# A change to a kernel

A Trainium2 kernel in Tile for eight cores. Each change is traced through the code before it is run; then its result is given, and at the end why.

## The inputs

From the reference program:

~~~python
D_MODEL = 1024
BATCH = 1
SEQ = 512
DEPTH = 2
N_META = 16
C_CONV = D_MODEL
CONV_K = 31
HEAD_DIM = 64
N_HEADS = D_MODEL // (2 * HEAD_DIM)
V_DIM = 2 * HEAD_DIM
Q_W = N_HEADS * 2 * HEAD_DIM
K_W = N_HEADS * 2 * HEAD_DIM
V_W = N_HEADS * V_DIM
GATE_W = 2 * D_MODEL
N_IN = 2 * C_CONV + Q_W + K_W + V_W + GATE_W
SPLITS = (2 * C_CONV, 2 * C_CONV + Q_W, 2 * C_CONV + Q_W + K_W, 2 * C_CONV + Q_W + K_W + V_W)
D_FF = 4 * D_MODEL
ROPE_THETA = 10000.0
BLOCK_Q = 128
NORM_EPS = 1e-6
SUBLN_EPS = 1e-5
kernel_name = 'hybrid_conformer_conv_diff_attn_gated'
_drawn_inputs = setup_float32
def setup_float32(seed: int = 0) -> dict:
    key = jax.random.key(0)
    ks = jax.random.split(key, 20)
    f32 = jnp.float32
    nrm = lambda k, shape, s: jax.random.normal(k, shape, f32) * s
    return {
        'x': nrm(ks[0], (BATCH, SEQ, D_MODEL), 1.0),
        'meta_tokens': nrm(ks[1], (N_META, D_MODEL), 1.0),
        'norm_mix': 1.0 + nrm(ks[2], (DEPTH, D_MODEL), 0.02),
        'w_in': nrm(ks[3], (DEPTH, D_MODEL, N_IN), D_MODEL ** -0.5),
        'b_glu': nrm(ks[4], (DEPTH, 2 * C_CONV), 0.02),
        'conv_w': nrm(ks[5], (DEPTH, CONV_K, C_CONV), CONV_K ** -0.5),
        'conv_b': nrm(ks[6], (DEPTH, C_CONV), 0.02),
        'conv_ln_g': 1.0 + nrm(ks[7], (DEPTH, C_CONV), 0.02),
        'conv_ln_b': nrm(ks[8], (DEPTH, C_CONV), 0.02),
        'w_pw': nrm(ks[9], (DEPTH, C_CONV, D_MODEL), C_CONV ** -0.5),
        'b_pw': nrm(ks[10], (DEPTH, D_MODEL), 0.02),
        'q_norm': 1.0 + nrm(ks[11], (DEPTH, HEAD_DIM), 0.02),
        'k_norm': 1.0 + nrm(ks[12], (DEPTH, HEAD_DIM), 0.02),
        'lambdas': nrm(ks[13], (DEPTH, 4, HEAD_DIM), 0.1),
        'subln': 1.0 + nrm(ks[14], (DEPTH, V_DIM), 0.02),
        'w_o': nrm(ks[15], (DEPTH, D_MODEL, D_MODEL), D_MODEL ** -0.5),
        'norm_mlp': 1.0 + nrm(ks[16], (DEPTH, D_MODEL), 0.02),
        'w_up': nrm(ks[17], (DEPTH, D_MODEL, D_FF), D_MODEL ** -0.5),
        'w_down': nrm(ks[18], (DEPTH, D_FF, D_MODEL), 0.5 * D_FF ** -0.5),
    }
def setup_float32(seed=0):
    import zlib
    import numpy as np
    out = dict(_drawn_inputs(seed))
    spreads = {}
    factors = {'norm_mix': 2.897,
     'b_glu': 5.955,
     'conv_b': 3.32,
     'conv_ln_g': 5.775,
     'conv_ln_b': 6.531,
     'b_pw': 3.861,
     'q_norm': 5.998,
     'k_norm': 7.381,
     'subln': 5.524,
     'norm_mlp': 3.897}
    for name, (base, spread) in spreads.items():
        noise = np.random.default_rng([zlib.crc32(name.encode()), seed]).standard_normal(out[name].shape)
        drawn = base * np.exp(spread * noise) if base else spread * noise
        out[name] = __import__('jax').numpy.asarray(drawn.astype(out[name].dtype))
    for name, factor in factors.items():
        out[name] = (out[name] * factor).astype(out[name].dtype)
    return out
def setup_inputs():
    return {k: jnp.asarray(v).astype(jnp.bfloat16) for k, v in setup_float32(0).items()}
~~~

## The kernel

This version passes the check below. Parts that the changes do not touch are left out, as marked.

~~~python
import math
import re
import ml_dtypes
import numpy as np
import concourse.bass as bass
from concourse import mybir
BF = mybir.dt.bfloat16
F32 = mybir.dt.float32
FR = mybir.dt.float32r
AF = mybir.ActivationFunctionType
OP = mybir.AluOpType
AX = mybir.AxisListType
ALL = ("core_a", "core_b", "hbm")
GROUPS = [list(range(8))]
DEPTH = 2
# ... lines 16 to 22 stand in the diff
BPC = NB // NCH
TAPS = 31
EPS = 1e-6
# ... lines 26 to 34 stand in the diff
        "meta_tokens": (None, ALL),
        "norm_mix": (None, ALL),
# ... lines 37 to 44 left out
        "w_up": (None, None, ALL),
        "w_down": (None, ALL, None),
# ... lines 47 to 49 left out
def _constants():
# ... lines 51 to 56 left out
    rot = np.zeros((128, 128), np.float32)
    rot[partner, p] = 1.0
# ... lines 59 to 79 left out
    f[1:16:2, 128:256] = 1.0 / D
    pf = np.concatenate([rot, f, cs.reshape(128, 2 * TOK)], axis=1)
    return _bf(pk), pf
def kernel(tc, ins, outs):
# ... lines 84 to 94 left out
    with (
        tc.sbuf_pool(name="const", bufs=1) as cp,
# ... lines 97 to 103 stand in the diff
        state, marks = {"idle": 0}, {}
# ... lines 105 to 112 left out
            return warm(pacc.tile([128, 512], F32, name="acc", tag="acc"), lambda t: t[:, 0:128])
        def pair():
            return warm(ppair.tile([128, 2, 512], F32, name="pair"), lambda t: t[:, 0, 0:128])
# ... lines 116 to 133 left out
        SEC_ORDER = [1, 0, 3, 2, 4, 5, 6]
        win = [wp.tile([128, 7, 8, 128], BF, name=f"win{l}") for l in range(DEPTH)]
        wpw = [wp.tile([128, 8, 128], BF, name=f"wpw{l}") for l in range(DEPTH)]
        wo = [wp.tile([128, 8, 128], BF, name=f"wo{l}") for l in range(DEPTH)]
        wup = [wp.tile([128, 8, 512], BF, name=f"wup{l}") for l in range(DEPTH)]
        wdn = [wp.tile([128, 4, 1024], BF, name=f"wdn{l}") for l in range(DEPTH)]
        def load_win(l, secs, ref=None):
            src = ins["w_in"][l].rearrange("(k p) (s c) -> p s k c", p=128, s=7)
            for s in secs:
                d = nc.sync.dma_start(out=win[l][:, s], in_=src[:, s, :, bass.ds(off, 128)])
                if ref is not None:
                    after(d, ref)
        def load_sq(l, ref):
            for t, n in ((wpw, "w_pw"), (wo, "w_o")):
                after(nc.sync.dma_start(out=t[l][:], in_=ins[n][l].rearrange("(k p) c -> p k c", p=128)), ref)
        def load_ff(l, t, n, ref, parts=(0, 1)):
            src = ins[n][l].rearrange("(k p) c -> p k c", p=128)
            step = src.shape[1] // 2
            for u in parts:
                ks = slice(u * step, u * step + step)
                after(nc.sync.dma_start(out=t[l][:, ks, :], in_=src[:, ks, :]), ref)
# ... lines 155 to 158 left out
        colg = cp.tile([128, 4], F32, name="colg")
# ... lines 160 to 204 left out
        def col(n, l, i=0):
# ... lines 206 to 208 left out
            if n == "b_glu":
                return colg[:, 2 * l + i : 2 * l + i + 1]
            return cols[:, base + l : base + l + 1]
        subg = cp.tile([128, DEPTH], F32, name="subg")
        nlam = cp.tile([128, DEPTH], F32, name="nlam")
        def column_consts():
# ... lines 215 to 218 left out
        def glu_consts():
# ... lines 220 to 222 left out
            nc.vector.tensor_copy(out=colg[:], in_=vps[:, 0:4])
        def lambda_consts():
            lam_init = [0.8 - 0.6 * math.exp(-0.3 * l) for l in range(DEPTH)]
            for l in range(DEPTH):
# ... lines 227 to 233 stand in the diff
            nc.vector.reduce_sum(out=lsum[:], in_=lprod[:], axis=AX.X)
            lex = cp.tile([128, DEPTH, 2], F32, name="lex")
# ... lines 236 to 239 left out
            for l in range(DEPTH):
                nc.vector.tensor_scalar(
                    out=nlam[:, l : l + 1], in0=nlam[:, l : l + 1], scalar1=-lam_init[l], scalar2=None, op0=OP.add
# ... lines 243 to 249 stand in the diff
                in1=taps[:, 0:4].unsqueeze(1).unsqueeze(3).to_broadcast([32, 4, 4, 32]),
                op=OP.mult,
            )
            yield
            ps = acc()
            for j in range(4):
                nc.tensor.matmul(
                    ps[:, 8 * j : 8 * j + 8],
                    lt[:, j].rearrange("p t c -> p (t c)"),
                    taps[:, 4:12],
                    start=True,
                    stop=True,
                )
            yield
            w = cp.tile([128, 4, 8, 32], BF, name=f"wcv{l}")
            nc.vector.tensor_tensor(
                out=w[:],
                in0=ps[:, 0:32].rearrange("p (j m) -> p j m", j=4).unsqueeze(3).to_broadcast([128, 4, 8, 32]),
                in1=eye32.unsqueeze(1).unsqueeze(1).to_broadcast([128, 4, 8, 32]),
                op=OP.mult,
            )
            wcv.append(w)
        def xb(n, shape, dt=BF):
            return xp.tile(shape, dt, name=n)
        C = range(NCH)
        def per_chunk(n, shape, dt=BF):
# ... lines 276 to 297 left out
        with tc.collective(replica_groups=GROUPS, shared_outs=shared, sems=n_sends) as cc:
# ... lines 299 to 306 left out
            rep = [sp.tile([128, 4, 28 + TOK], BF, name="rep")] * DEPTH
# ... lines 308 to 312 left out
            def norm_send(l, c, gname, dst, lo=False):
                hs = h[:, sl(c)]
                hb = wk.tile([128, NT], BF, name="hb", tag="b1", bufs=NB1)
                marks["hb", l, c] = nc.scalar.activation(out=hb[:], in_=hs, func=AF.Copy, scale=col(gname, l))
                send(dst[:], hb[:], repeat="R p f -> S p R f")
                yield
                sq = wk.tile([128, NT], BF, name="hsq", tag="b1", bufs=NB1)
                nc.scalar.activation(out=sq[:], in_=hs, func=AF.Square)
                state["sq", c] = sq
                if lo:
                    state["hb", c] = hb
            def low_send(c):
                hl = wk.tile([128, NT], BF, name="hl", tag="b1", bufs=NB1)
                nc.vector.scalar_tensor_tensor(
                    out=hl[:], in0=h[:, sl(c)], scalar=col("norm_mix", 0), in1=state["hb", c][:], op0=OP.mult, op1=OP.subtract
                )
                send(e_v[0, c][:], hl[:], repeat="R p f -> S p R f")
            def once(f):
                f()
# ... lines 332 to 338 stand in the diff
                hb = wk.tile([128, NT], BF, name="hb", tag="b1", bufs=NB1)
                nc.vector.scalar_tensor_tensor(
                    out=hb[:], in0=delta, scalar=col(gname, l), in1=state["hg", c][:], op0=OP.mult, op1=OP.add
                )
                send(dst[:], hb[:], repeat="R p f -> S p R f")
            def square(c):
                sq = wk.tile([128, NT], BF, name="hsq", tag="b1", bufs=NB1)
                nc.scalar.activation(out=sq[:], in_=h[:, sl(c)], func=AF.Square)
                state["sq", c] = sq
            def stat_send(c, sdst):
# ... lines 349 to 369 stand in the diff
                nc.scalar.activation(out=e[:], in_=e[:], func=AF.Ln, bias=1.0)
                yield
                sg = wk.tile(shape, dt, name=f"sgs{name}")
                nc.scalar.activation(out=sg[:], in_=e[:], func=AF.Exp, scale=-1.0)
                return sg
            def proj(l, c, s, ps_ap, lo=False):
                srcs = [e_u[l, c]] + ([e_v[l, c]] if lo else [])
# ... lines 377 to 385 left out
            def gemm(ps_ap, w, e):
                n = e.shape[1]
                for k in range(n):
                    nc.tensor.matmul(ps_ap, w[:, k, :], e[:, k, :], start=(k == 0), stop=(k == n - 1))
            def evac(dst, src, gain=None):
                if gain is not None:
                    if state["engine"] == "A":
                        return nc.scalar.activation(out=dst, in_=src, func=AF.Copy, scale=gain)
                    return nc.vector.tensor_scalar(out=dst, in0=src, scalar1=gain, scalar2=None, op0=OP.mult)
                if state["engine"] == "A":
                    return nc.scalar.activation(out=dst, in_=src, func=AF.Copy)
                return nc.vector.tensor_copy(out=dst, in_=src)
# ... lines 398 to 404 stand in the diff
                pg = acc()
                proj(l, c, 1, pg[:, 0:NT])
                yield
                gz = wk.tile([128, NT], BF, name="gz", tag="b1", bufs=NB1)
                nc.vector.tensor_tensor(out=gz[:], in0=pg[:, 0:NT], in1=state["r", l, c][:], op=OP.mult)
                yield
                nc.vector.tensor_scalar(
                    out=gz[:], in0=gz[:], scalar1=col("b_glu", l, 1), scalar2=CLAMP, op0=OP.add, op1=OP.max
                )
                yield
                state["gg", l, c] = yield from sigmoid(gz[:], [128, NT], "g")
            def t_glu(l, c):
# ... lines 417 to 423 stand in the diff
                    out=abuf[l][:, 31 + c * NT : 31 + (c + 1) * NT],
                    in0=za[:],
                    scalar=col("b_glu", l, 0),
                    in1=state["gg", l, c][:],
                    op0=OP.add,
# ... lines 429 to 435 stand in the diff
                    nc.tensor.matmul(
                        pr[32 * t : 32 * t + 32, 0:w],
                        ident[:, 32 * j : 32 * j + 32],
                        abuf[l][:, x0 + t : x1 + t],
# ... lines 440 to 444 left out
                dst = rep[l][:, j, x0:x1]
                evac(dst, pr[:, 0:w])
            def t_conv(l, c):
                pc = acc()
                for m in range(8):
                    for j in range(4):
                        nc.tensor.matmul(
                            pc[32 * j : 32 * j + 32, 0:NT],
                            wcv[l][:, j, m, :],
                            rep[l][:, j, c * NT + 4 * m : c * NT + 4 * m + NT],
# ... lines 455 to 460 left out
                marks["cv", l, c] = nc.scalar.activation(
# ... lines 462 to 464 left out
                cq = wk.tile([128, NT], BF, name="cvq", tag="b1", bufs=NB1)
# ... lines 466 to 468 left out
            def t_cstat(l, c):
                ps = acc()
# ... lines 471 to 477 stand in the diff
                cb = state["cb", l, c]
                pm0, pm1 = acc(), acc()
# ... lines 480 to 492 stand in the diff
                yield
                nc.scalar.activation(out=var[:], in_=var[:], func=AF.Ln, bias=epsc[:, 0:1])
                yield
                nc.scalar.activation(out=var[:], in_=var[:], func=AF.Exp, scale=-0.5)
                yield
                xh = wk.tile([128, NT], BF, name="lnxh", tag="b1", bufs=NB1)
                nc.vector.scalar_tensor_tensor(
                    out=xh[:], in0=xc[:], scalar=col("conv_ln_g", l), in1=var[:], op0=OP.mult, op1=OP.mult
                )
                yield
                xm = wk.tile([128, NT], BF, name="lnxm", tag="b1", bufs=NB1)
# ... lines 504 to 507 left out
                sg = yield from sigmoid(xm[:], [128, NT], "ln")
                yield
                a2 = wk.tile([128, NT], BF, name="lna2", tag="b1", bufs=NB1)
                marks["ln", l, c] = nc.vector.scalar_tensor_tensor(
                    out=a2[:], in0=xh[:], scalar=col("conv_ln_b", l), in1=sg[:], op0=OP.add, op1=OP.mult
                )
                send(e_a[l, c], a2[:], repeat="R p f -> S p R f")
            def t_qk(l, c, i):
# ... lines 516 to 526 stand in the diff
                prot = acc()
                nc.tensor.matmul(
# ... lines 529 to 535 stand in the diff
                nc.vector.tensor_tensor(out=t1[:], in0=t1[:], in1=t2[:], op=OP.add)
            def t_rope(l, c, i):
                pss = acc()
# ... lines 539 to 545 stand in the diff
                yield
# ... lines 547 to 553 stand in the diff
                yield
            def t_v(l, c):
                pv = acc()
                proj(l, c, 4, pv[:, 0:NT])
                yield
                vT = wk.tile([128, NT], BF, name="vT")
                nc.vector.tensor_tensor(out=vT[:], in0=pv[:, 0:NT], in1=state["r", l, c][:], op=OP.mult)
                state["vT", l, c] = vT
            def t_vt(l, c):
                vT = state["vT", l, c]
                tv = tpt()
                for b in range(BPC):
                    nc.tensor.transpose(tv[0:BLK, 128 * b : 128 * b + 128], vT[:, BLK * b : BLK * b + BLK], ident)
                yield
                evac(
                    vtok[l][:, BPC * c : BPC * c + BPC, :],
                    tv[0:BLK, 0 : 128 * BPC].rearrange("p (b e) -> p b e", b=BPC),
# ... lines 571 to 577 stand in the diff
                yield
                nc.vector.tensor_tensor(out=gz[:, i, :], in0=pg[:, 0:NT], in1=state["r", l, c][:], op=OP.mult)
                if i == 1:
# ... lines 581 to 583 left out
                    state["sg", l, c] = yield from sigmoid(gz[:], [128, 2, NT], "ca")
            def t_s(l, c, bi):
                i = c * BPC + bi
# ... lines 587 to 591 left out
                for x0, x1 in parts:
                    ps = pair()
                    w = x1 - x0
# ... lines 595 to 625 left out
                pr = wk.tile([BLK, 2, TOK], BF, name="pr", bufs=3)
                rs = wk.tile([BLK, 2, 2], F32, name="rs")
# ... lines 628 to 638 left out
                if np_ == 2:
                    nc.vector.tensor_tensor(out=rs[:, 0, :], in0=rs[:, 0, :], in1=rs[:, 1, :], op=OP.add)
                ri = wk.tile([BLK, 2], F32, name="ri")
                marks["s", l, c, bi] = nc.vector.reciprocal(out=ri[:], in_=rs[:, 0, :])
# ... lines 643 to 654 left out
                state["pr", l, c, bi] = pr, dg
# ... lines 656 to 662 stand in the diff
                    tp = acc()
                    for j in range(j0, j1):
                        for cm in range(2):
                            nc.tensor.matmul(
                                tp[0:BLK, BLK * (j - j0) : BLK * (j - j0) + BLK],
                                pr[:, cm, BLK * j : BLK * j + BLK],
# ... lines 669 to 674 left out
                for (j0, j1), tp in zip(spans, banks):
                    evac(aT[:, BLK * j0 : BLK * j1], tp[0:BLK, 0 : BLK * (j1 - j0)])
                state["aT", l, c, bi] = aT
            def t_av(l, c, bi):
                i = c * BPC + bi
                aT = state["aT", l, c, bi]
# ... lines 681 to 704 left out
            def t_sub(l, c):
# ... lines 706 to 712 stand in the diff
                yield
                ma = state["ma", l, c]
                nc.vector.tensor_tensor(out=ma[:], in0=ma[:], in1=orr[:], op=OP.mult)
            def t_pw(l, c):
# ... lines 717 to 723 stand in the diff
                yield
                mb = wk.tile([128, NT], BF, name="mb", tag="b1", bufs=NB1)
                nc.vector.tensor_tensor(out=mb[:], in0=mc[:], in1=state["ma", l, c][:], op=OP.add)
                send(e_m[l, c], mb[:], repeat="R p f -> S p R f")
            def t_wo(l, c):
                pp = acc()
                gemm(pp[:, 0:NT], wo[l], e_m[l, c])
# ... lines 731 to 736 left out
            def t_vstat(l, c):
                yield from stat_send(c, s_v[l, c])
            def t_up(l, c, m):
                if ("ff", l, c) not in state:
                    state["ff", l, c] = wk.tile([128, 4, NT], BF, name="ff")
# ... lines 742 to 748 stand in the diff
                    marks["up", l, c, m] = nc.vector.tensor_scalar(
                        out=rl[:], in0=pp[:, 0:NT], scalar1=0.0, scalar2=None, op0=OP.max
# ... lines 751 to 753 left out
                if state["engine"] == "A":
                    nc.scalar.activation(out=ff, in_=rl[:], func=AF.Square)
                else:
                    nc.vector.tensor_tensor(out=ff, in0=rl[:], in1=rl[:], op=OP.mult)
            def t_down(l, c, j):
# ... lines 759 to 762 left out
                gemm(pp[:, 0:NT], wdn[l][:, :, 128 * j : 128 * j + 128], state["ff", l, c])
# ... lines 764 to 766 left out
                if left == 0:
                    send(e_d[l, c][:], dn[:], rearrange="R p S f -> S p R f")
            def t_rstd2(l, c):
                state["r2", l, c] = yield from rstd_bc(s_v[l, c], -1.0)
            def t_sum(l, c):
                pp = acc()
# ... lines 773 to 779 stand in the diff
                    add_send(l + 1, c, "norm_mix", e_u[l + 1, c], t[:])
# ... lines 781 to 784 left out
                else:
                    yield
                    ob = wk.tile([128, NT], BF, name="ob", tag="b1", bufs=NB1)
                    nc.vector.tensor_tensor(out=ob[:], in0=t[:], in1=h[:, sl(c)], op=OP.add)
                    state["ob", c] = ob
            def t_ustat(l, c):
                yield from stat_send(c, s_u[l, c])
            def t_out(c):
                ob = state["ob", c]
                tv = tpt()
                for b in range(BPC):
                    nc.tensor.transpose(tv[0:BLK, 128 * b : 128 * b + 128], ob[:, BLK * b : BLK * b + BLK], ident)
                yield
                os_ = wk.tile([BLK, BPC, 128], BF, name="os")
                nc.vector.tensor_copy(out=os_[:], in_=tv[0:BLK, 0 : 128 * BPC].rearrange("p (b e) -> p b e", b=BPC))
                send(e_o[c], os_[:], repeat="R p b f -> S p b R f")
                stage_out(c)
            tasks = {}
            def task(key, fn, spec, deps):
                chain = []
                for w in spec.split():
                    head = re.match(r"([PADGE])(\d+)(?:/(\d+))?", w)
                    gets = [(n, int(m or 1)) for n, m in re.findall(r"\+([a-z]\w*)(?:\*(\d+))?", w)]
                    puts = [(n, int(m or 1)) for n, m in re.findall(r"-([a-z]\w*)(?:\*(\d+))?", w)]
# ... lines 809 to 887 stand in the diff
                        n = pos.index((l, c, b))
                        pairs = 2 if nk > 440 else 1
                        d = [(("rope", *lc, 0), 0), (("rope", *lc, 1), 0), (("lamc",), 0)]
                        if n:
                            d.append((("s", *pos[n - 1]), -5000))
                        task(
                            ("s", *lc, b),
                            lambda l=l, c=c, b=b: t_s(l, c, b),
                            f"P{180 + int(0.9 * nk)}+pair*{pairs}+pr D{200 + int(2 * nk)} A{380 + int(2 * nk)}-pair*{pairs}"
                            f" D{330 + 70 * pairs}",
                            d,
                        )
                        task(
                            ("pt", *lc, b),
                            lambda l=l, c=c, b=b: t_pt(l, c, b),
                            f"P{100 * (i + 1) + 20}+acc*{pairs}+aT-pr E{80 * pairs + int(1.0 * nk)}/{60 + 90 * pairs + int(0.75 * nk)}-acc*{pairs}",
                            [(("s", *lc, b), 0)] + ([(("pt", *pos[n - 1]), -2000)] if n else []),
                        )
                        task(
                            ("av", *lc, b),
                            lambda l=l, c=c, b=b: t_av(l, c, b),
                            f"P{56 * (i + 1) + 20}+acc-aT A120 D220-acc",
                            [(("pt", *lc, b), 0), (("vt", *lc), 0), (("br", *lc, 1), 0)]
                            + ([(("av", *pos[n - 1]), -2000)] if n else []),
                        )
# ... lines 913 to 988 stand in the diff
                users = {n: [] for n in nodes}
# ... lines 990 to 1044 left out
            def stage_out(c):
# ... lines 1046 to 1052 left out
                t0 = (c * BPC + b0) * BLK - META
                t1 = (c * BPC + BPC) * BLK - META
                nc.scalar.dma_start(
                    out=out[0, t0:t1, :].rearrange("(b p) f -> p b f", p=BLK),
                    in_=e_o[c][:, b0:BPC, :, :].rearrange("p b r f -> p b (r f)"),
                )
            state["engine"] = "D"
            for c in range(NCH):
                tx = tpt()
                for b in range(BPC):
                    nc.tensor.transpose(
                        tx[:, BLK * b : BLK * b + BLK], xt[:, c * BPC + b, :], ident[0:BLK, 0:BLK]
                    )
                nc.vector.tensor_copy(out=h[:, sl(c)], in_=tx[:, 0:NT])
                for _ in norm_send(0, c, "norm_mix", e_u[0, c], lo=True):
# ... lines 1068 to 1074 stand in the diff
            load_win(0, SEC_ORDER[4:7], hb1)
            after(
                nc.sync.dma_start(
                    out=lamt[:].rearrange("p l f d -> p (l f d)"),
                    in_=ins["lambdas"].rearrange("l f d -> (l f d)").unsqueeze(0).to_broadcast([128, DEPTH * 256]),
# ... lines 1080 to 1101 stand in the diff
                running = {}
                for t0, k, i, eng, idle in plan():
                    state["engine"] = eng
                    if eng == "P":
# ... lines 1106 to 1110 left out
                    if done is True and k in loads:
                        mk = {"conv": "cv"}.get(k[0], k[0])
                        loads[k](marks[(mk, *k[1:])])
~~~

## The check

Each version is built for the chip and then run in the instruction-level simulator with its race detector on. The run must end, and the outputs must be finite and agree with the reference within bounds. A version can fail by a data race, a semaphore race, a deadlock, NaN or inf, wrong values, a read of memory that it has not written, or a refusal by the build. The simulator fills memory that was never written with NaN and refuses most reads of bytes that still belong to an earlier tile. Tile gives a tile its slot at its first write; tiles of one tag take their slots in the order in which the code first writes them, while other ready work may be reordered; a deadlock over slots is found when the kernel is built. The race detector takes semaphore waits and drains, with what follows from them, as order. Queue order serves between TensorE's matmuls and transposes, except in the row-tile case below; on another engine it does not order a compute instruction's write after an earlier compute instruction's read, whatever the distance. It also counts as data races, when nothing orders them, two engines on one PSUM bank and 32-partition quadrant, reads included; two matmuls from different row tiles of one tiling mode into one bank and quadrant; and two Pool instructions in which different Q7 cores both read or both write the same 16 partitions, the cores being counted from each operand's start partition. A wait on an engine's compute instruction covers its earlier compute instructions. Most reads of SBUF or PSUM bytes last written under another tensor's name are refused, padding included.

## Change 1, to the kernel above

~~~diff
--- before.py
+++ after.py
@@ -16,7 +16,7 @@
 D = 1024
 TOK = 528
 META = 16
-NCH = 2
+NCH = 3
 NT = TOK // NCH
 BLK = 88
 NB = TOK // BLK
@@ -26,9 +26,10 @@
 SUB_EPS = 1e-5
 NEG = -1e30
 CLAMP = -40.0
-STOCK = {"acc": 4, "pair": 2, "f": 7, "g": 2, "pr": 3, "aT": 2}
-BIAS = 12000
-NB1 = 10
+STOCK = {"acc": 4, "pair": 2, "f": 10, "g": 2, "pr": 3, "aT": 2}
+BIAS = 4000
+NB1 = 14
+NF1 = 10
 def input_shard_spec():
     return {
         "x": (None, None, ALL),
@@ -97,7 +98,7 @@
         tc.sbuf_pool(name="wts", bufs=1) as wp,
         tc.sbuf_pool(name="xch", bufs=1) as xp,
         tc.sbuf_pool(name="st", bufs=1) as sp,
-        tc.sbuf_pool(name="wk", bufs=2) as wk,
+        tc.sbuf_pool(name="wk", bufs=NCH) as wk,
         tc.psum_pool(name="acc", bufs=4) as pacc,
         tc.psum_pool(name="pair", bufs=2) as ppair,
     ):
@@ -227,7 +228,7 @@
                 nc.vector.tensor_scalar(
                     out=subg[:, l : l + 1], in0=col("subln", l), scalar1=1.0 - lam_init[l], scalar2=None, op0=OP.mult
                 )
-            lprod = wk.tile([128, DEPTH * 2, 64], F32, name="lprod", tag="f1", bufs=7)
+            lprod = wk.tile([128, DEPTH * 2, 64], F32, name="lprod", tag="f2", bufs=2)
             lv = lamt[:].rearrange("p l (h two) d -> p (l h) two d", two=2)
             nc.vector.tensor_tensor(out=lprod[:], in0=lv[:, :, 0, :], in1=lv[:, :, 1, :], op=OP.mult)
             lsum = cp.tile([128, DEPTH * 2], F32, name="lsum")
@@ -243,7 +244,7 @@
                 )
         wcv = []
         def layer_consts(l):
-            lt = wk.tile([32, 4, 4, 32], BF, name="cvl", tag="f1", bufs=7)
+            lt = wk.tile([32, 4, 4, 32], BF, name="cvl", tag="f2", bufs=2)
             nc.vector.tensor_tensor(
                 out=lt[:],
                 in0=cwt[:, l, :].rearrange("p (j c) -> p j c", j=4).unsqueeze(2).to_broadcast([32, 4, 4, 32]),
@@ -332,7 +333,7 @@
                 return
                 yield
             def scaled(c, gname, l):
-                hg = wk.tile([128, NT], F32, name="hg", bufs=2)
+                hg = wk.tile([128, NT], F32, name="hg")
                 nc.scalar.activation(out=hg[:], in_=h[:, sl(c)], func=AF.Copy, scale=col(gname, l))
                 state["hg", c] = hg
             def add_send(l, c, gname, dst, delta):
@@ -349,21 +350,21 @@
                 ps = acc()
                 nc.tensor.matmul(ps[0:1, 0:NT], onec[:], state["sq", c][:], start=True, stop=True)
                 yield
-                st = wk.tile([1, NT], F32, name="hst", tag="s1", bufs=3)
+                st = wk.tile([1, NT], F32, name="hst", tag="s1", bufs=4)
                 evac(st[:], ps[0:1, 0:NT])
                 send(sdst[:], st[:], repeat="R p f -> S (R p) f")
             def rstd_bc(sstat, scale_exp):
                 ps = acc()
                 nc.tensor.matmul(ps[:, 0:NT], ones8[:, 0, :].bitcast(FR), sstat[:].bitcast(FR), start=True, stop=True)
                 yield
-                ln = wk.tile([128, NT], F32, name="rln", tag="f1", bufs=7)
+                ln = wk.tile([128, NT], F32, name="rln", tag="f1", bufs=NF1)
                 nc.scalar.activation(out=ln[:], in_=ps[:, 0:NT], func=AF.Ln, scale=1.0 / D, bias=epsc[:, 0:1])
                 yield
                 r = wk.tile([128, NT], F32, name="rbc")
                 nc.scalar.activation(out=r[:], in_=ln[:], func=AF.Exp, scale=scale_exp)
                 return r
             def sigmoid(z, shape, name, dt=BF):
-                etag, ebufs = ("f1", 7) if len(shape) == 2 else ("f2", 2)
+                etag, ebufs = ("f1", NF1) if len(shape) == 2 else ("f2", 2)
                 e = wk.tile(shape, F32, name=f"sge{name}", tag=etag, bufs=ebufs)
                 nc.scalar.activation(out=e[:], in_=z, func=AF.Exp, scale=-1.0)
                 yield
@@ -398,7 +399,7 @@
             def t_rstd(l, c):
                 state["r", l, c] = yield from rstd_bc(s_u[l, c], -0.5)
                 yield
-                se = wk.tile([8, NT], BF, name="seps", tag="s2", bufs=2)
+                se = wk.tile([8, NT], BF, name="seps", tag="s2", bufs=NCH)
                 nc.gpsimd.tensor_scalar(out=se[:], in0=s_u[l, c][:], scalar1=EPS, scalar2=None, op0=OP.mult)
                 state["se", l, c] = se
             def t_gate(l, c):
@@ -417,7 +418,7 @@
                 pa = acc()
                 proj(l, c, 0, pa[:, 0:NT])
                 yield
-                za = wk.tile([128, NT], F32, name="za", tag="f1", bufs=7)
+                za = wk.tile([128, NT], F32, name="za", tag="f1", bufs=NF1)
                 nc.vector.tensor_tensor(out=za[:], in0=pa[:, 0:NT], in1=state["r", l, c][:], op=OP.mult)
                 yield
                 marks["glu", l, c] = nc.vector.scalar_tensor_tensor(
@@ -429,7 +430,7 @@
                     op1=OP.mult,
                 )
             def t_rep(l, c, j):
-                x0, x1 = (0, 28 + NT) if c == 0 else (28 + NT, 28 + TOK)
+                x0, x1 = 28 + c * NT if c else 0, 28 + (c + 1) * NT
                 w = x1 - x0
                 pr = acc()
                 for t in range(4):
@@ -471,7 +472,7 @@
                 nc.tensor.matmul(ps[0:2, 0:NT], sel2[:, 0, :], state["cb", l, c][:], start=True, stop=False)
                 nc.tensor.matmul(ps[0:2, 0:NT], sel2[:, 1, :], state["cq", l, c][:], start=False, stop=True)
                 yield
-                st = wk.tile([2, NT], F32, name="cst", tag="s1", bufs=3)
+                st = wk.tile([2, NT], F32, name="cst", tag="s1", bufs=4)
                 evac(st[:], ps[0:2, 0:NT])
                 send(s_c[l, c][:], st[:], repeat="R p f -> S (R p) f")
             def t_ln(l, c):
@@ -480,13 +481,13 @@
                 nc.tensor.matmul(pm0[:, 0:NT], fsel[:, 0:128].bitcast(FR), s_c[l, c][:].bitcast(FR), start=True, stop=True)
                 nc.tensor.matmul(pm1[:, 0:NT], fsel[:, 128:256].bitcast(FR), s_c[l, c][:].bitcast(FR), start=True, stop=True)
                 yield
-                m2 = wk.tile([128, NT], F32, name="lnm2", tag="f1", bufs=7)
+                m2 = wk.tile([128, NT], F32, name="lnm2", tag="f1", bufs=NF1)
                 nc.scalar.activation(out=m2[:], in_=pm0[:, 0:NT], func=AF.Square)
                 yield
-                xc = wk.tile([128, NT], F32, name="lnxc", tag="f1", bufs=7)
+                xc = wk.tile([128, NT], F32, name="lnxc", tag="f1", bufs=NF1)
                 nc.vector.tensor_tensor(out=xc[:], in0=cb[:], in1=pm0[:, 0:NT], op=OP.subtract)
                 yield
-                var = wk.tile([128, NT], F32, name="lnvar", tag="f1", bufs=7)
+                var = wk.tile([128, NT], F32, name="lnvar", tag="f1", bufs=NF1)
                 nc.vector.tensor_tensor(out=var[:], in0=pm1[:, 0:NT], in1=m2[:], op=OP.subtract)
                 yield
                 nc.vector.tensor_scalar(out=var[:], in0=var[:], scalar1=0.0, scalar2=None, op0=OP.max)
@@ -516,11 +517,11 @@
                 pqk = acc()
                 proj(l, c, 2 + i, pqk[:, 0:NT], lo=(l == 0))
                 yield
-                qkb = wk.tile([128, NT], F32, name="qkb", tag="f1", bufs=7)
+                qkb = wk.tile([128, NT], F32, name="qkb", tag="f1", bufs=NF1)
                 evac(qkb[:], pqk[:, 0:NT], col(("q_norm", "k_norm")[i], l))
                 state["qkb", l, c, i] = qkb
                 yield
-                sq = wk.tile([128, NT], BF, name="qksq", bufs=4)
+                sq = wk.tile([128, NT], BF, name="qksq", bufs=2 * NCH)
                 nc.scalar.activation(out=sq[:], in_=pqk[:, 0:NT], func=AF.Square)
                 state["qsq", l, c, i] = sq
             def t_rot(l, c, i):
@@ -529,7 +530,7 @@
                     prot[:, 0:NT], rotm.bitcast(FR), state["qkb", l, c, i][:].bitcast(FR), start=True, stop=True
                 )
                 yield
-                t2 = wk.tile([128, NT], F32, name="rt2", tag="f1", bufs=7)
+                t2 = wk.tile([128, NT], F32, name="rt2", tag="f1", bufs=NF1)
                 nc.vector.tensor_tensor(out=t2[:], in0=prot[:, 0:NT], in1=cs[:, 1, sl(c)], op=OP.mult)
                 yield
                 t1 = state["t1", l, c, i]
@@ -539,7 +540,7 @@
                 nc.tensor.matmul(pss[:, 0:NT], blk64, state["qsq", l, c, i][:], start=True, stop=False)
                 nc.tensor.matmul(pss[:, 0:NT], onesd[:], state["se", l, c][:], start=False, stop=True)
                 yield
-                rq = wk.tile([128, NT], F32, name="rqk", tag="f1", bufs=7)
+                rq = wk.tile([128, NT], F32, name="rqk", tag="f1", bufs=NF1)
                 nc.scalar.activation(out=rq[:], in_=pss[:, 0:NT], func=AF.Ln, bias=epsc[:, 1:2])
                 yield
                 nc.scalar.activation(out=rq[:], in_=rq[:], func=AF.Exp, scale=-0.5)
@@ -547,7 +548,7 @@
                 nc.vector.tensor_tensor(out=qkf[l][:, i, sl(c)], in0=state["t1", l, c, i][:], in1=rq[:], op=OP.mult)
             def t_cos(l, c, i):
                 qkb = state["qkb", l, c, i]
-                t1 = wk.tile([128, NT], F32, name="rt1", tag="f1", bufs=7)
+                t1 = wk.tile([128, NT], F32, name="rt1", tag="f1", bufs=NF1)
                 nc.gpsimd.tensor_tensor(out=t1[:], in0=qkb[:], in1=cs[:, 0, sl(c)], op=OP.mult)
                 state["t1", l, c, i] = t1
                 return
@@ -571,7 +572,7 @@
                 )
             def t_br(l, c, i):
                 if i == 0:
-                    state["gz2", l, c] = wk.tile([128, 2, NT], BF, name="gz2", tag="b2", bufs=2)
+                    state["gz2", l, c] = wk.tile([128, 2, NT], BF, name="gz2", tag="b2", bufs=NCH)
                 gz = state["gz2", l, c]
                 pg = acc()
                 proj(l, c, 5 + i, pg[:, 0:NT])
@@ -656,7 +657,7 @@
             def t_pt(l, c, bi):
                 i = c * BPC + bi
                 pr, dg = state["pr", l, c, bi]
-                aT = wk.tile([BLK, TOK], BF, name="aT")
+                aT = wk.tile([BLK, TOK], BF, name="aT", bufs=2)
                 spans = [(0, min(i + 1, 5))] + ([(5, 6)] if i == 5 else [])
                 banks = []
                 for j0, j1 in spans:
@@ -706,7 +707,7 @@
                 pm = acc()
                 nc.tensor.matmul(pm[:, 0:NT], ones128, state["osq", l, c][:], start=True, stop=True)
                 yield
-                orr = wk.tile([128, NT], F32, name="orr", tag="f1", bufs=7)
+                orr = wk.tile([128, NT], F32, name="orr", tag="f1", bufs=NF1)
                 marks["sub", l, c] = nc.scalar.activation(out=orr[:], in_=pm[:, 0:NT], func=AF.Ln, bias=epsc[:, 2:3])
                 yield
                 nc.scalar.activation(out=orr[:], in_=orr[:], func=AF.Exp, scale=-0.5)
@@ -717,7 +718,7 @@
                 pp = acc()
                 gemm(pp[:, 0:NT], wpw[l], e_a[l, c])
                 yield
-                mc = wk.tile([128, NT], F32, name="mc", tag="f1", bufs=7)
+                mc = wk.tile([128, NT], F32, name="mc", tag="f1", bufs=NF1)
                 nc.vector.scalar_tensor_tensor(
                     out=mc[:], in0=pp[:, 0:NT], scalar=col("b_pw", l), in1=state["sg", l, c][:, 0, :], op0=OP.add, op1=OP.mult
                 )
@@ -742,7 +743,7 @@
                 pp = acc()
                 gemm(pp[:, 0:NT], wup[l][:, :, 128 * m : 128 * m + 128], e_v[l, c])
                 yield
-                rl = wk.tile([128, NT], F32, name="rl", tag="f1", bufs=7)
+                rl = wk.tile([128, NT], F32, name="rl", tag="f1", bufs=NF1)
                 if state["engine"] == "A":
                     marks["up", l, c, m] = nc.scalar.activation(out=rl[:], in_=pp[:, 0:NT], func=AF.Relu)
                 else:
@@ -773,7 +774,7 @@
                 for k in range(8):
                     nc.tensor.matmul(pp[:, 0:NT], ident, e_d[l, c][:, k, :], start=(k == 0), stop=(k == 7))
                 yield
-                t = wk.tile([128, NT], F32, name="dsum", tag="f1", bufs=7)
+                t = wk.tile([128, NT], F32, name="dsum", tag="f1", bufs=NF1)
                 nc.vector.tensor_tensor(out=t[:], in0=pp[:, 0:NT], in1=state["r2", l, c][:], op=OP.mult)
                 if l + 1 < DEPTH:
                     yield
@@ -809,79 +810,82 @@
                     ns = {"D": int(head.group(2)), "A": int(head.group(3))} if head.group(3) else {head.group(1): int(head.group(2))}
                     chain.append((ns, gets, puts))
                 tasks[key] = (fn, chain, [(d if len(d) == 3 else (d[0], d[1], -1)) for d in deps])
-            X, XS = 2300, 1000
-            G = 984
+            X, XS = 800 + int(5.7 * NT), 1000
+            G = 8 * int(NT / 1.95)
+            A1, D1, D3, D2 = 40 + int(1.04 * NT), 65 + int(1.06 * NT), 65 + int(1.28 * NT), 65 + int(0.55 * NT)
+            S = 20 + int(0.45 * NT)
             first = {}
-            task(("colg",), glu_consts, "P30+acc D80-acc", [])
-            task(("colc",), column_consts, "P40+acc D100-acc", [])
-            task(("low",), lambda: (yield from once(lambda: low_send(1))), "D404", [])
-            task(("lamc",), lambda_consts, "D700+f-f A250 D400", [(("colc",), 0)])
+            task(("colg",), glu_consts, f"P30+acc D80-acc", [])
+            task(("colc",), column_consts, f"P40+acc D100-acc", [])
+            for c in C[1:]:
+                task(("low", c), lambda c=c: (yield from once(lambda: low_send(c))), f"D{D3}", [])
+            task(("lamc",), lambda_consts, f"D700+g-g A250 D400", [(("colc",), 0)])
             for l in range(DEPTH):
-                task(("cw", l), lambda l=l: layer_consts(l), "D500+f P120+acc D900-acc-f", [])
+                task(("cw", l), lambda l=l: layer_consts(l), f"D500+g P120+acc D900-acc-g", [])
             pos = [(l, c, b) for l in range(DEPTH) for c in C for b in range(BPC)]
             for l in range(DEPTH):
                 for c in C:
                     u, us = [], []
                     if l > 0:
-                        task(("ustat", l, c), lambda l=l, c=c: t_ustat(l, c), "P130+acc E340/300-acc", [(("sum", l - 1, c), 0)])
+                        task(("ustat", l, c), lambda l=l, c=c: t_ustat(l, c), f"P{S}+acc E{D1}/{A1}-acc", [(("sum", l - 1, c), 0)])
                         u = [(("sum", l - 1, c), X, 2)]
                         us = [(("ustat", l, c), XS)]
                     lo = 2 if l == 0 else 1
                     lc = (l, c)
                     rs = [(("rstd", *lc), 0, 2)]
-                    task(("rstd", *lc), lambda l=l, c=c: t_rstd(l, c), "P130+acc+f A350-acc A350-f G300", us)
-                    task(("gate", *lc), lambda l=l, c=c: t_gate(l, c), f"P{G}+acc+f D344-acc D200 A313 A313 A313-f", u + rs + [(("colg",), -500)])
-                    task(("glu", *lc), lambda l=l, c=c: t_glu(l, c), f"P{G}+acc+f D344-acc D404-f", [(("gate", *lc), -600)] + rs)
+                    task(("rstd", *lc), lambda l=l, c=c: t_rstd(l, c), f"P{S}+acc+f A{A1 + 30}-acc A{A1 + 30}-f G300", us)
+                    task(("gate", *lc), lambda l=l, c=c: t_gate(l, c), f"P{G}+acc+f D{D1}-acc D{D2} A{A1} A{A1} A{A1}-f", u + rs + [(("colg",), -500)])
+                    task(("glu", *lc), lambda l=l, c=c: t_glu(l, c), f"P{G}+acc+f D{D1}-acc D{D3}-f", [(("gate", *lc), -600)] + rs)
                     for j in range(4):
                         task(
                             ("rep", *lc, j),
                             lambda l=l, c=c, j=j: t_rep(l, c, j),
-                            "P200+acc E350/350-acc",
-                            [(("glu", *lc), 0)] + ([(("rep", l, 0, j), 0)] if c else []),
+                            f"P{60 + NT // 2}+acc E{D1 + 20}/{A1 + 30}-acc",
+                            [(("glu", *lc), 0)] + ([(("rep", l, c - 1, j), 0)] if c else []),
                         )
                     task(
                         ("conv", *lc),
                         lambda l=l, c=c: t_conv(l, c),
-                        "P1000+acc A350-acc D206",
+                        f"P{G + 100}+acc A{A1 + 30}-acc D{D2}",
                         [(("rep", *lc, j), 0) for j in range(4)] + [(("cw", l), 0), (("colc",), 0)],
                     )
-                    task(("cstat", *lc), lambda l=l, c=c: t_cstat(l, c), "P260+acc E340/300-acc", [(("conv", *lc), 0)])
+                    task(("cstat", *lc), lambda l=l, c=c: t_cstat(l, c), f"P{3 * S - 30}+acc E{D1}/{A1}-acc", [(("conv", *lc), 0)])
                     task(
                         ("ln", *lc),
                         lambda l=l, c=c: t_ln(l, c),
-                        "P250+acc*2+f*4 A313 D344-acc D344-acc D206 A313 A313 D344 D140 A313 A313 A313-f*4 D344",
+                        f"P{2 * S}+acc*2+f*4 A{A1} D{D1}-acc D{D1}-acc D{D2} A{A1} A{A1} D{D1} D{D2 - 60} A{A1} A{A1} A{A1}-f*4 D{D1}",
                         [(("cstat", *lc), XS)],
                     )
                     for i in range(2):
                         task(
-                            ("qk", *lc, i), lambda l=l, c=c, i=i: t_qk(l, c, i), f"P{G * lo}+acc+f E340/400 A300-acc", u + [(("colc",), -500)]
+                            ("qk", *lc, i), lambda l=l, c=c, i=i: t_qk(l, c, i), f"P{G * lo}+acc+f E{D1}/{A1 + 60} A{A1}-acc", u + [(("colc",), -500)]
                         )
                         task(
                             ("cos", *lc, i),
                             lambda l=l, c=c, i=i: t_cos(l, c, i),
-                            "G700+f",
+                            f"G{200 + 2 * NT}+f",
                             [(("qk", *lc, i), 0, 1), (("colc",), 0)],
                         )
                         task(
                             ("rot", *lc, i),
                             lambda l=l, c=c, i=i: t_rot(l, c, i),
-                            "P130+acc+f D344-acc D344-f*2",
+                            f"P{S}+acc+f D{D1}-acc D{D1}-f*2",
                             [(("qk", *lc, i), 0, 1), (("cos", *lc, i), -600)],
                         )
                         task(
                             ("rope", *lc, i),
                             lambda l=l, c=c, i=i: t_rope(l, c, i),
-                            "P240+acc+f A350-acc A313 D344-f*2",
+                            f"P{2 * S}+acc+f A{A1 + 30}-acc A{A1} D{D1}-f*2",
                             [(("qk", *lc, i), 0), (("rot", *lc, i), -900), (("rstd", *lc), 0)],
                         )
                         task(
                             ("br", *lc, i),
                             lambda l=l, c=c, i=i: t_br(l, c, i),
-                            f"P{G}+acc D344-acc" + (" D140+g A540 A540 A540-g" if i else ""),
+                            f"P{G}+acc D{D1}-acc" + (f" D{D2 - 60}+g A{2 * A1 - 40} A{2 * A1 - 40} A{2 * A1 - 40}-g" if i else ""),
                             u + rs + ([(("br", *lc, 0), 0)] if i else []),
                         )
-                    task(("v", *lc), lambda l=l, c=c: t_v(l, c), f"P{G}+acc D344-acc", u + rs)
-                    task(("vt", *lc), lambda l=l, c=c: t_vt(l, c), "P170+acc E270/400-acc", [(("v", *lc), 0)])
+                    task(("v", *lc), lambda l=l, c=c: t_v(l, c), f"P{G}+acc D{D1}-acc", u + rs)
+                    task(("vt", *lc), lambda l=l, c=c: t_vt(l, c), f"P{60 * BPC}+acc E{90 * BPC}/{130 * BPC}-acc", [(("v", *lc), 0)])
                     for b in range(BPC):
                         i = c * BPC + b
                         nk = BLK * (i + 1)
@@ -913,76 +917,76 @@
                     task(
                         ("sub", *lc),
                         lambda l=l, c=c: t_sub(l, c),
-                        "P120+acc+f A350-acc A313 D344-f",
+                        f"P{S}+acc+f A{A1 + 30}-acc A{A1} D{D1}-f",
                         [(("av", *lc, b), 0) for b in range(BPC)],
                     )
                     task(
                         ("pw", *lc),
                         lambda l=l, c=c: t_pw(l, c),
-                        f"P{G}+acc+f D404-acc D344-f",
+                        f"P{G}+acc+f D{D3}-acc D{D1}-f",
                         [(("ln", *lc), X), (("br", *lc, 1), 0), (("sub", *lc), -1200)],
                     )
                     task(
                         ("wo", *lc),
                         lambda l=l, c=c: t_wo(l, c),
-                        f"P{G}+acc D404 D344-acc A313",
+                        f"P{G}+acc D{D3} D{D1}-acc A{A1}",
                         [(("pw", *lc), X), (("sub", *lc), X + 344), (("hgv", *lc), 0)],
                     )
                     task(
                         ("hgv", *lc),
                         lambda l=l, c=c: (yield from once(lambda: scaled(c, "norm_mlp", l))),
-                        "A313",
+                        f"A{A1}",
                         [(("colc",), 0)] + ([(("sum", l - 1, c), 0)] if l else []),
                     )
                     if l + 1 < DEPTH:
                         task(
                             ("hgu", *lc),
                             lambda l=l, c=c: (yield from once(lambda: scaled(c, "norm_mix", l + 1))),
-                            "A313",
+                            f"A{A1}",
                             [(("wo", *lc), 0)],
                         )
-                    task(("vstat", *lc), lambda l=l, c=c: t_vstat(l, c), "P130+acc E340/300-acc", [(("wo", *lc), 0)])
+                    task(("vstat", *lc), lambda l=l, c=c: t_vstat(l, c), f"P{S}+acc E{D1}/{A1}-acc", [(("wo", *lc), 0)])
                     for m in range(4):
                         task(
                             ("up", *lc, m),
                             lambda l=l, c=c, m=m: t_up(l, c, m),
-                            f"P{G}+acc+f E350/280-acc E344/313-f",
+                            f"P{G}+acc+f E{D1}/{A1 - 20}-acc E{D1}/{A1}-f",
                             [(("wo", *lc), X, 1)],
                         )
                     for j in range(8):
                         task(
                             ("dn", *lc, j),
                             lambda l=l, c=c, j=j: t_down(l, c, j),
-                            "P492+acc E340/280-acc",
+                            f"P{G // 2}+acc E{D1}/{A1 - 20}-acc",
                             [(("up", *lc, m), 0) for m in range(4)],
                         )
-                    task(("rstd2", *lc), lambda l=l, c=c: t_rstd2(l, c), "P130+acc+f A350-acc A350-f", [(("vstat", *lc), XS)])
+                    task(("rstd2", *lc), lambda l=l, c=c: t_rstd2(l, c), f"P{S}+acc+f A{A1 + 30}-acc A{A1 + 30}-f", [(("vstat", *lc), XS)])
                     task(
                         ("sum", *lc),
                         lambda l=l, c=c: t_sum(l, c),
-                        f"P{G}+acc+f D344-acc " + ("D404 D344-f A313" if l + 1 < DEPTH else "D344-f"),
+                        f"P{G}+acc+f D{D1}-acc " + (f"D{D3} D{D1}-f A{A1}" if l + 1 < DEPTH else f"D{D1}-f"),
                         [(("dn", *lc, j), X) for j in range(8)]
                         + [(("rstd2", *lc), 0)]
                         + ([(("hgu", *lc), 0)] if l + 1 < DEPTH else []),
                     )
                     if l == DEPTH - 1:
-                        task(("out", c), lambda c=c: t_out(c), "P170+acc D270-acc", [(("sum", *lc), 0)])
+                        task(("out", c), lambda c=c: t_out(c), f"P{60 * BPC}+acc D{90 * BPC}-acc", [(("sum", *lc), 0)])
             first["colg",] = 1000
             first["colc",] = 4000
-            first["low",] = 4500
-            first["gate", 0, 1] = first["rstd", 0, 1] = 1600
-            for c in C:
-                first["qk", 0, c, 1] = 4600 + 4900 * c
-                first["qk", 0, c, 0] = 6000 + 3500 * c
-                first["rope", 0, c, 0] = first["rope", 0, c, 1] = 8200
-                first["v", 0, c] = 11200
-                first["br", 0, c, 0] = 12600
-                first["br", 0, c, 1] = 14100
-            first["cos", 0, 0, 0] = first["cos", 0, 0, 1] = 8200
-            first["rot", 0, 0, 0] = first["rot", 0, 0, 1] = 8200
             first["lamc",] = 15000
             first["cw", 0] = 5000
             first["cw", 1] = 20000
+            for c in C:
+                first["gate", 0, c] = first["rstd", 0, c] = 1100 * c
+                if c:
+                    first["low", c] = 4300
+                first["qk", 0, c, 1] = 4500 + (4500 + 1000 * c if c else 0)
+                first["qk", 0, c, 0] = 6000 + (3000 + 1000 * c if c else 0)
+                for i in range(2):
+                    first["cos", 0, c, i] = first["rot", 0, c, i] = first["rope", 0, c, i] = 8000
+                first["v", 0, c] = 12000
+                first["br", 0, c, 0] = 13500
+                first["br", 0, c, 1] = 15000
             def plan():
                 gap = 180
                 nodes = {(k, i): b for k, t in tasks.items() for i, b in enumerate(t[1])}
@@ -1068,7 +1072,7 @@
                     pass
                 for _ in stat_send(c, s_u[0, c]):
                     pass
-            hb1 = marks["hb", 0, 1]
+            hb1 = marks["hb", 0, NCH - 1]
             low_send(0)
             load_win(0, SEC_ORDER[2:4], hb1)
             after(nc.sync.dma_start(out=pf[:], in_=pf_d[:, :]), hb1)
@@ -1080,22 +1084,22 @@
                 ),
                 hb1,
             )
+            lw = [2, 3, 1, 0, 5, 4, 6]
             loads = {
-                ("glu", 0, 0): lambda m: load_sq(0, m),
-                ("conv", 0, 0): lambda m: load_ff(0, wup, "w_up", m),
-                ("s", 0, 0, 0): lambda m: load_ff(0, wdn, "w_down", m, [0]),
-                ("s", 0, 0, 1): lambda m: load_ff(0, wdn, "w_down", m, [1]),
-                ("s", 0, 0, 2): lambda m: load_win(1, SEC_ORDER[0:1], m),
-                ("sub", 0, 0): lambda m: load_win(1, SEC_ORDER[1:2], m),
-                ("s", 0, 1, 0): lambda m: load_win(1, SEC_ORDER[2:3], m),
-                ("s", 0, 1, 1): lambda m: load_win(1, SEC_ORDER[3:4], m),
-                ("up", 0, 0, 0): lambda m: load_win(1, SEC_ORDER[4:5], m),
-                ("up", 0, 0, 2): lambda m: load_win(1, SEC_ORDER[5:6], m),
-                ("up", 0, 0, 3): lambda m: load_win(1, SEC_ORDER[6:7], m),
+                ("s", 0, 0, 0): lambda m: load_sq(0, m),
+                ("s", 0, 0, 1): lambda m: load_ff(0, wup, "w_up", m, [0]),
+                ("sub", 0, 0): lambda m: load_ff(0, wup, "w_up", m, [1]),
+                ("s", 0, 1, 0): lambda m: load_ff(0, wdn, "w_down", m, [0]),
+                ("s", 0, 1, 1): lambda m: load_ff(0, wdn, "w_down", m, [1]),
+                ("sub", 0, 1): lambda m: load_win(1, lw[0:2], m),
+                ("s", 0, 2, 0): lambda m: load_win(1, lw[2:4], m),
+                ("up", 0, 0, 0): lambda m: load_win(1, lw[4:5], m),
+                ("up", 0, 0, 2): lambda m: load_win(1, lw[5:6], m),
+                ("s", 0, 2, 1): lambda m: load_win(1, lw[6:7], m),
                 ("glu", 1, 0): lambda m: load_sq(1, m),
-                ("s", 1, 0, 0): lambda m: load_ff(1, wup, "w_up", m, [0]),
-                ("s", 1, 0, 1): lambda m: load_ff(1, wup, "w_up", m, [1]),
-                ("s", 1, 0, 2): lambda m: load_ff(1, wdn, "w_down", m, [0]),
+                ("conv", 1, 0): lambda m: load_ff(1, wup, "w_up", m, [0]),
+                ("s", 1, 0, 0): lambda m: load_ff(1, wup, "w_up", m, [1]),
+                ("s", 1, 0, 1): lambda m: load_ff(1, wdn, "w_down", m, [0]),
                 ("sub", 1, 0): lambda m: load_ff(1, wdn, "w_down", m, [1]),
             }
             with tc.manual_schedule(engines={PE, mybir.EngineType.Activation, mybir.EngineType.DVE, mybir.EngineType.Pool}):
~~~

### Trace

1. Hunks in order.
 - `NCH = 3`: NT = 528/3 = 176, BPC = 6//3 = 2.
 - STOCK f 10, NB1 14, NF1 10, BIAS 4000.
 - `wk` default bufs becomes NCH.
 - `lprod` and `cvl` move from tag f1 to f2 (bufs 2).
 - `hg` takes the default 3; s1 becomes 4; f1 becomes NF1 throughout; s2, `gz2` become NCH; `qksq` 6; `aT` pinned at 2.
 - `t_rep` column bounds.
 - Task durations become functions of NT; `low` becomes one task per chunk after the first; lamc and cw book `g`; rep depends on chunk c-1; `first` times change.
 - `hb1` follows the last chunk; the `loads` table is rekeyed.

2. `t_rep`: does the conditional bind over the pair? `x0, x1 = 28 + c * NT if c else 0, 28 + (c + 1) * NT` is a pair whose first item alone is conditional. c=0 gives (0, 204), c=1 (204, 380), c=2 (380, 556). The widths 204, 176, 176 fit one bank and tile rep's 28+528 = 556 columns exactly.
 The source is `abuf[l][:, x0 + t : x1 + t]` with t up to 3, so it ends at 207, 383, 559. `t_glu` of chunk c writes up to 31 + (c+1)*176 = 207, 383, 559. No column from a later chunk is read.

3. `t_conv` reads `c * NT + 4 * m`, NT wide, m up to 7. For c=1 that is 176..380, needing rep 0 and rep 1. conv depends on rep(c), and rep(c) on `("rep", l, c - 1, j)`. For c=2 it is 352..556. Closed by the new c-1 dependency; the old form would have named chunk 0 only.

4. Space. f1: 10*176*4 = 7040 bytes against 7*264*4 = 7392. b1: 14*352 = 4928 against 10*528 = 5280. Chunk-sized tiles going from 2 to 3 buffers keep their product (3*704 = 2*1056). `os` is 3*2*128*2 = 1536, the same as 2*3*128*2. f2 slots stay set by `sgeca`, 2*176*4 = 1408 bytes, above lprod's 4*64*4 = 1024 and cvl's 1024. Growth is confined to small tiles with default bufs.

5. f1 slots against STOCK. Booked per task: rstd and rstd2 1 each (`rln`), gate 1 (`sge`), glu 1 (`za`), ln 4 (`m2`, `xc`, `var`, `sge`), qk 1, cos 1, rot 1 then -2, rope 1 then -2, and sub, pw, up, sum 1 each. NF1 equals the stock of 10. With lprod and cvl gone from f1, lamc and cw no longer book f. Counts agree.

6. lprod is written and read by `reduce_sum` with no yield printed between, under `D700+g-g`. cvl is taken at `D500+g`, last read by the matmuls of the P stage, and freed at the following D stage. br takes `+g` one stage before `sigmoid` allocates its 3-D `e`, and frees it at the last Exp. Bookings bracket every life, with 2 slots and a stock of 2.

7. Negative lags were sized for NT=264. Could a shortened chain read a state too early? Stage code is emitted in the order that `plan()` returns; the lags are checked here on planned starts.
 - glu after gate, -600: final stage at least -600+720+251 = +371 after gate's end. Fine.
 - rot after cos, -600: the stage reading `state["t1"]` starts at least at -600+99+251 = -250, while cos (552 long) starts at -552. Fine.
 - rope after rot, -900: the last stage is at least -900+198+253+223 = -226, rot's in-place add starts at -251. Fine, and both are on DVE, whose planned stages presumably do not overlap.
 - pw after sub, -1200: the last stage is at least -1200+720+290 = -190, sub's `ma` multiply starts at -251. Fine.
 Any `gap = 180` only widens these.

8. `low`. The prologue calls `low_send(0)`; tasks handle c = 1 and 2. `state["hb", c]` is set by `norm_send(..., lo=True)` for all three. The lambda binds `c=c`, and `once` is a generator. qk of c=1, 2 reads e_v[0, c] with `first` 10000 or 11000, against 4300 for low, so sends are coded well before reads. Peers overwrite e_v[0, c] only after wo, which needs e_m[0, c]; a core's e_m follows its av, s, rope and qk of that chunk. The reuse is ordered by that chain.

9. `hg` and `rbc`. Per chunk, hgv is read in wo, and hgu depends on wo; hgv of layer 1 depends on sum, which reads hgu. One live tile per chunk, 3 slots. `rbc` serves both r and r2: r's last readers (glu through ln, v, br) precede wo, and r2 follows vstat, hence wo. v precedes wo through vt and av. Again one per chunk.

10. b1 has no printed stock. Could 14 slots lock? Early allocations: hb and hsq for three chunks (6), hl0 (7), gz for three gates (10), hl1 and hl2 (12). hb1 is third, so a strict rotation wants it at the seventeenth. conv cannot start before cw(0) at 5000, after low at 4300 should have freed it. Later long lives are cq, held from conv to cstat, and the three cb tiles (if they carry this tag; their line is left out); briefer are sq, xh, xm, a2, mb, add_send's hb, ob and layer 1's gz. No hold reaching 14 shows, though the full planned order is left out.

11. Loads. `lw` split as [2,3], [1,0], [5], [4], [6] covers seven sections. BPC is 2, so no key uses block 2. wpw and wo load at s(0,0,0), ahead of pw(0,0) by dependency through sub. wup[0] loads at s(0,0,1) and sub(0,0), ahead of up(0,0). wdn[0] loads at s(0,1,0) and s(0,1,1), which dn(0,0) does not depend on. Is it coded first? br(0,0,1) starts no earlier than 15000, av follows it, then sub, pw, X = 800+1003 = 1803, wo, X again, up, dn: beyond about 22000. qk of chunk 1 opens at 10000, so s(0,1,*) falls several thousand earlier. By time, not by dependency, the order holds. w_in[1] sections need s(0,2,1) and sub(0,1) before qk(1,0), which is later by further dn and sum exchanges. Layer 1's wup and wdn keys precede their users by dependency in chunk 0.

12. Attention reads keys and values of earlier chunks while s depends on rope of its own chunk. s(c,b) also follows the previous s by -5000, and chunk 0's qk opens at 4500/6000 against 10000 for chunk 1, so chunk 0's rope should be coded first. In layer 1 the sums arrive in chunk order. `pairs` and `spans` depend on i up to 5 as before.

13. Operand limits. Matmul widths of 176 and 204 fp32 stay inside one bank. The task strings keep integer fields (A1=223, D1=251, D2=161, D3=290, S=99), so the regular expression parses them. s1 with 4 and s2 with 3 slots match three chunks. The semaphore count `n_sends` is set in lines left out; three chunks add a modest number of sends.

14. Weighing. No certain fault appears. The riskiest new access is dn(0,0) reading wdn[0], whose load is keyed on chunk 1's scores; the printed `first` times and the two X delays close it. Second is unbooked b1, closed by the count to 14 as far as printed. The forecast is a pass.

Verdict before the run: it passes the check (chance of passing: 82 in 100).

### Result

The version passed the check.

## Why change 1 passed

A near version read memory that it had not written, or went out of bounds:

~~~text
concourse.bass_interp.WorkerFailure: Worker process crashed during simulation: 2 (exit code 1), 7 (exit code 1)
Worker 2 raised RuntimeError: Attempt to read data for sbuf tensor wdn1_136 (id: 18) accessed memory that's uninitialized
(The other workers' errors are in this exception's `raised`, and on stderr.)
~~~

From that version to this one:

~~~diff
--- before.py
+++ after.py
@@ -28,5 +28,5 @@
 CLAMP = -40.0
 STOCK = {"acc": 4, "pair": 2, "f": 10, "g": 2, "pr": 3, "aT": 2}
-BIAS = 12000
+BIAS = 4000
 NB1 = 14
 NF1 = 10
@@ -1092,16 +1092,14 @@
                 ("s", 0, 1, 0): lambda m: load_ff(0, wdn, "w_down", m, [0]),
                 ("s", 0, 1, 1): lambda m: load_ff(0, wdn, "w_down", m, [1]),
-                ("sub", 0, 1): lambda m: load_win(1, lw[0:1], m),
-                ("up", 0, 0, 0): lambda m: load_win(1, lw[1:2], m),
-                ("up", 0, 0, 2): lambda m: load_win(1, lw[2:3], m),
-                ("s", 0, 2, 0): lambda m: load_win(1, lw[3:4], m),
-                ("up", 0, 1, 0): lambda m: load_win(1, lw[4:5], m),
-                ("up", 0, 1, 1): lambda m: load_win(1, lw[5:6], m),
-                ("up", 0, 1, 2): lambda m: load_win(1, lw[6:7], m),
+                ("sub", 0, 1): lambda m: load_win(1, lw[0:2], m),
+                ("s", 0, 2, 0): lambda m: load_win(1, lw[2:4], m),
+                ("up", 0, 0, 0): lambda m: load_win(1, lw[4:5], m),
+                ("up", 0, 0, 2): lambda m: load_win(1, lw[5:6], m),
+                ("s", 0, 2, 1): lambda m: load_win(1, lw[6:7], m),
                 ("glu", 1, 0): lambda m: load_sq(1, m),
-                ("s", 1, 0, 0): lambda m: load_ff(1, wup, "w_up", m, [0]),
-                ("s", 1, 0, 1): lambda m: load_ff(1, wup, "w_up", m, [1]),
-                ("s", 1, 1, 0): lambda m: load_ff(1, wdn, "w_down", m, [0]),
-                ("s", 1, 1, 1): lambda m: load_ff(1, wdn, "w_down", m, [1]),
+                ("conv", 1, 0): lambda m: load_ff(1, wup, "w_up", m, [0]),
+                ("s", 1, 0, 0): lambda m: load_ff(1, wup, "w_up", m, [1]),
+                ("s", 1, 0, 1): lambda m: load_ff(1, wdn, "w_down", m, [0]),
+                ("sub", 1, 0): lambda m: load_ff(1, wdn, "w_down", m, [1]),
             }
             with tc.manual_schedule(engines={PE, mybir.EngineType.Activation, mybir.EngineType.DVE, mybir.EngineType.Pool}):
~~~

The place most easily broken is the `loads` table. The closing loop issues a load when its key's task is done: `if done is True and k in loads`. A reader written earlier in the code than that load finds unwritten bytes. The decisive rule comes from the message: such a read, of SBUF weight bytes that have not yet been written, is refused.

The near version keyed both halves of layer 1's `wdn` on `("s", 1, 1, 0)` and `("s", 1, 1, 1)`. The first user, `("dn", 1, 0, j)`, runs `gemm` over all four k blocks of `wdn[1]` and so needs both halves, but within layer 1 its chain goes through `up`, `wo`, `sub`, `av`, `pt` and `s` of chunk 0 only. Nothing printed puts chunk 1's scores first. The message names `wdn1_136` and no instruction. The only printed reader of `wdn` is `t_down`, and `dn` of chunk 1 depends on both keys, which points to chunk 0's `dn`.

Here the keys are `("s", 1, 0, 1)` and `("sub", 1, 0)`, both ancestors of `dn` for chunk 0. The two-chunk kernel had the same safeguard: `("s", 1, 0, 2)` and `("sub", 1, 0)`.

`BIAS`, whose use is left out, and the keys of layer 1's `w_in` and `w_up` also differ. No run with only some of these edits is shown. `wdn[0]` remains keyed on chunk 1's scores, so its order rests on the plan, which held in this run.

On a chip. No chip run of this version is shown, and a pass in the simulator leaves that open.

The trace in hindsight. The forecast was right. Step 11 decided it: "Layer 1's wup and wdn keys precede their users by dependency" covers the tensor that the near version's message names.

One claim in step 11 is false: "w_in[1] sections need s(0,2,1) and sub(0,1) before qk(1,0)". With `lw`, `s(0,2,1)` loads section 6, used by `br(1,0,1)`; `qk(1,0)` uses sections 2 and 3, loaded at `sub(0,1)`. The margin for `wdn[0]` in the same step was also incomplete: it counted from `qk` of chunk 1 at 10000, but every `s` depends on `lamc` too, whose `first` is 15000.

Steps 7, 8, 11 and 12 rested on the planner's timing, whose code is largely left out, and step 10 on the full planned order, left out too. The pass settles, for this plan, the wdn[0] order, the remaining `win[1]` order and the b1 doubt.

To carry over. When weight loads are rekeyed to finished tasks after a chunk count changes, check that each key is a dependency ancestor of the load's first reader. A key in a later chunk leaves the order to the planner's timing.
